# Final token-output stage of layer 1: half-by-half products for the second token tile, and a three-way split of its last add and store

A Trainium2 kernel in raw Bass, reviewed for correctness before it was run.

## The reference

~~~python
import math
import jax, jax.numpy as jnp
from jax import lax
import numpy as np
D_MODEL = 1024
BATCH = 1
SEQ = 256
DEPTH = 1
CHUNK = 64
N_META = 16
BLOCK = math.gcd(N_META, CHUNK)
N_MIXERS = 2
N_LAYERS_A = (DEPTH + N_MIXERS - 1) // N_MIXERS
N_LAYERS_B = DEPTH // N_MIXERS
EPS = 1e-6
D_FF = 2816
A_HEADS = 8
A_DK = D_MODEL // 2 // A_HEADS
A_DV = D_MODEL // A_HEADS
A_CONV = 4
A_QK = A_HEADS * A_DK
A_V = A_HEADS * A_DV
A_COLS = 2 * A_QK + 2 * A_V + 2 * A_HEADS
B_HEADS = 8
B_DK = 128
B_DV = D_MODEL // B_HEADS
B_F = B_HEADS * B_DK
B_I = B_HEADS * B_DV
B_COLS = 2 * B_F + 2 * B_I
def rmsnorm(x, g):
    xf = x.astype(jnp.float32)
    y = xf * lax.rsqrt(jnp.mean(xf * xf, axis=-1, keepdims=True) + EPS)
    return (y * g.astype(jnp.float32)).astype(x.dtype)
def swiglu(x, w_in, w_out):
    gu = x @ w_in
    return (jax.nn.silu(gu[..., :D_FF]) * gu[..., D_FF:]) @ w_out
def causal_conv(x, w, b):
    kw, c = w.shape
    y = lax.conv_general_dilated(x, w[:, None, :].astype(x.dtype), window_strides=(1,),
                                 padding=[(kw - 1, 0)], dimension_numbers=('NWC', 'WIO', 'NWC'),
                                 feature_group_count=c)
    return y + b.astype(y.dtype)
def to_blocks(x):
    bsz, t = x.shape[0], x.shape[1]
    x = x.reshape((bsz, t // BLOCK, BLOCK) + x.shape[2:])
    return jnp.swapaxes(jnp.moveaxis(x, 1, 0), 2, 3)
def from_blocks(x):
    nb, bsz, h, l, d = x.shape
    x = jnp.moveaxis(jnp.swapaxes(x, 2, 3), 0, 1)
    return x.reshape(bsz, nb * l, h * d)
def mlstm_scan(q, k, v, ig, lf):
    _, bsz, nh, l, dk = q.shape
    dv = v.shape[-1]
    causal = jnp.tril(jnp.ones((l, l), dtype=bool))
    def step(carry, xs):
        c_prev, n_prev, m_prev = carry
        qb, kb, vb, ib, fb = xs
        bcum = jnp.cumsum(fb, axis=-1)
        dmat = jnp.where(causal, bcum[..., :, None] - bcum[..., None, :] + ib[..., None, :], -jnp.inf)
        g_inter = bcum + m_prev[..., None]
        m = jnp.maximum(g_inter, jnp.max(dmat, axis=-1))
        w_intra = jnp.exp(dmat - m[..., None])
        w_inter = jnp.exp(g_inter - m)
        s = jnp.einsum('bhld,bhsd->bhls', qb, kb) * w_intra
        num = jnp.einsum('bhls,bhsv->bhlv', s, vb) + w_inter[..., None] * jnp.einsum('bhvd,bhld->bhlv', c_prev, qb)
        den = jnp.sum(s, axis=-1) + w_inter * jnp.einsum('bhd,bhld->bhl', n_prev, qb)
        hb = num / jnp.maximum(jnp.abs(den), jnp.exp(-m))[..., None]
        b_last = bcum[..., -1]
        g_state = b_last[..., None] - bcum + ib
        m_new = jnp.maximum(b_last + m_prev, jnp.max(g_state, axis=-1))
        w_s = jnp.exp(g_state - m_new[..., None])
        decay = jnp.exp(b_last + m_prev - m_new)
        c_new = decay[..., None, None] * c_prev + jnp.einsum('bhsv,bhsd->bhvd', vb * w_s[..., None], kb)
        n_new = decay[..., None] * n_prev + jnp.einsum('bhs,bhsd->bhd', w_s, kb)
        return (c_new, n_new, m_new), hb
    init = (jnp.zeros((bsz, nh, dv, dk), jnp.float32), jnp.zeros((bsz, nh, dk), jnp.float32),
            jnp.zeros((bsz, nh), jnp.float32))
    _, hs = lax.scan(step, init, (q, k, v, ig, lf))
    return hs
def hgrn2_scan(q, k, v, lf):
    _, bsz, nh, l, dk = q.shape
    dv = v.shape[-1]
    causal = jnp.tril(jnp.ones((l, l), dtype=bool))
    def step(s_prev, xs):
        qb, kb, vb, fb = xs
        bcum = jnp.cumsum(fb, axis=-2)
        rel = jnp.where(causal[:, :, None], bcum[..., :, None, :] - bcum[..., None, :, :], -jnp.inf)
        a = jnp.sum(qb[..., :, None, :] * jnp.exp(rel) * kb[..., None, :, :], axis=-1)
        o = jnp.einsum('bhls,bhsv->bhlv', a, vb) + jnp.einsum('bhld,bhdv->bhlv', qb * jnp.exp(bcum), s_prev)
        b_last = bcum[..., -1, :]
        s_new = jnp.exp(b_last)[..., None] * s_prev + jnp.einsum(
            'bhsd,bhsv->bhdv', kb * jnp.exp(b_last[..., None, :] - bcum), vb)
        return s_new, o
    _, os_ = lax.scan(step, jnp.zeros((bsz, nh, dk, dv), jnp.float32), (q, k, v, lf))
    return os_
def mlstm_mixer(u, w_in, conv_w, conv_b, gate_b, w_out):
    bsz, t, _ = u.shape
    z = u @ w_in
    qk = jax.nn.silu(causal_conv(z[..., :2 * A_QK], conv_w, conv_b))
    v = z[..., 2 * A_QK:2 * A_QK + A_V]
    og = z[..., 2 * A_QK + A_V:2 * A_QK + 2 * A_V]
    gates = z[..., 2 * A_QK + 2 * A_V:].astype(jnp.float32) + gate_b.astype(jnp.float32)
    q = qk[..., :A_QK].reshape(bsz, t, A_HEADS, A_DK).astype(jnp.float32) * (A_DK ** -0.5)
    k = qk[..., A_QK:].reshape(bsz, t, A_HEADS, A_DK).astype(jnp.float32)
    v = v.reshape(bsz, t, A_HEADS, A_DV).astype(jnp.float32)
    ig = gates[..., :A_HEADS]
    lf = jax.nn.log_sigmoid(gates[..., A_HEADS:])
    hs = mlstm_scan(to_blocks(q), to_blocks(k), to_blocks(v), to_blocks(ig), to_blocks(lf))
    y = from_blocks(hs).astype(u.dtype) * jax.nn.sigmoid(og)
    return y @ w_out
def hgrn2_mixer(u, w_in, f_bias, lower_bound, g_norm, w_out):
    bsz, t, _ = u.shape
    z = u @ w_in
    q = jax.nn.silu(z[..., :B_F])
    fpre = z[..., B_F:2 * B_F].astype(jnp.float32) + f_bias.astype(jnp.float32)
    i_in = z[..., 2 * B_F:2 * B_F + B_I]
    g = z[..., 2 * B_F + B_I:]
    lf = jnp.logaddexp(jnp.log(lower_bound), jnp.log1p(-lower_bound) + jax.nn.log_sigmoid(fpre))
    k = (1.0 - lower_bound) * jax.nn.sigmoid(-fpre)
    q = q.reshape(bsz, t, B_HEADS, B_DK).astype(jnp.float32)
    k = k.reshape(bsz, t, B_HEADS, B_DK)
    lf = lf.reshape(bsz, t, B_HEADS, B_DK)
    v = i_in.reshape(bsz, t, B_HEADS, B_DV).astype(jnp.float32)
    o = hgrn2_scan(to_blocks(q), to_blocks(k), to_blocks(v), to_blocks(lf))
    y = from_blocks(o).astype(u.dtype) * jax.nn.sigmoid(g)
    return rmsnorm(y, g_norm) @ w_out
def first_inputs(seed: int = 0) -> dict:
    key = jax.random.key(seed)
    ks = jax.random.split(key, 16)
    f32 = jnp.float32
    x = jax.random.normal(ks[0], (BATCH, SEQ, D_MODEL), f32)
    meta_tokens = jax.random.normal(ks[1], (N_META, D_MODEL), f32)
    norm_gains = 1.0 + 0.1 * jax.random.normal(ks[2], (DEPTH, 6, D_MODEL), f32)
    ffn_w_in = jax.random.normal(ks[3], (DEPTH, 2, D_MODEL, 2 * D_FF), f32) * D_MODEL ** -0.5
    ffn_w_out = jax.random.normal(ks[4], (DEPTH, 2, D_FF, D_MODEL), f32) * D_FF ** -0.5
    a_w_in = jax.random.normal(ks[5], (N_LAYERS_A, D_MODEL, A_COLS), f32) * D_MODEL ** -0.5
    a_conv_w = jax.random.normal(ks[6], (N_LAYERS_A, A_CONV, 2 * A_QK), f32) * A_CONV ** -0.5
    a_conv_b = 0.01 * jax.random.normal(ks[7], (N_LAYERS_A, 2 * A_QK), f32)
    i_bias = 0.1 * jax.random.normal(ks[8], (N_LAYERS_A, A_HEADS), f32)
    f_bias_a = jnp.linspace(3.0, 6.0, A_HEADS, dtype=f32)[None, :] + 0.1 * jax.random.normal(ks[9], (N_LAYERS_A, A_HEADS), f32)
    a_gate_b = jnp.concatenate([i_bias, f_bias_a], axis=-1)
    a_w_out = jax.random.normal(ks[10], (N_LAYERS_A, A_V, D_MODEL), f32) * A_V ** -0.5
    b_w_in = jax.random.normal(ks[11], (N_LAYERS_B, D_MODEL, B_COLS), f32) * D_MODEL ** -0.5
    b_f_bias = 0.1 * jax.random.normal(ks[12], (N_LAYERS_B, B_F), f32)
    b_lb_raw = 0.5 * jax.random.normal(ks[13], (DEPTH, B_F), f32)
    b_g_norm = 1.0 + 0.1 * jax.random.normal(ks[14], (N_LAYERS_B, B_I), f32)
    b_w_out = jax.random.normal(ks[15], (N_LAYERS_B, B_I, D_MODEL), f32) * B_I ** -0.5
    return {'x': x, 'meta_tokens': meta_tokens, 'norm_gains': norm_gains, 'ffn_w_in': ffn_w_in,
            'ffn_w_out': ffn_w_out, 'a_w_in': a_w_in, 'a_conv_w': a_conv_w, 'a_conv_b': a_conv_b,
            'a_gate_b': a_gate_b, 'a_w_out': a_w_out, 'b_w_in': b_w_in, 'b_f_bias': b_f_bias,
            'b_lb_raw': b_lb_raw, 'b_g_norm': b_g_norm, 'b_w_out': b_w_out}
def first_block(x, meta_tokens, norm_gains, ffn_w_in, ffn_w_out, a_w_in, a_conv_w, a_conv_b, a_gate_b,
              a_w_out, b_w_in, b_f_bias, b_lb_raw, b_g_norm, b_w_out):
    bsz = x.shape[0]
    meta = jnp.broadcast_to(meta_tokens[None].astype(x.dtype), (bsz, N_META, D_MODEL))
    h = jnp.concatenate([meta, x], axis=1)
    sm = jax.nn.softmax(b_lb_raw.astype(jnp.float32), axis=0)
    lb_all = jnp.cumsum(sm, axis=0) - sm[0]
    for i in range(DEPTH):
        gn = norm_gains[i]
        h = h + 0.5 * rmsnorm(swiglu(rmsnorm(h, gn[0]), ffn_w_in[i, 0], ffn_w_out[i, 0]), gn[1])
        u = rmsnorm(h, gn[2])
        j = i // N_MIXERS
        if i % N_MIXERS == 0:
            y = mlstm_mixer(u, a_w_in[j], a_conv_w[j], a_conv_b[j], a_gate_b[j], a_w_out[j])
        else:
            y = hgrn2_mixer(u, b_w_in[j], b_f_bias[j], lb_all[i], b_g_norm[j], b_w_out[j])
        h = h + rmsnorm(y, gn[3])
        h = h + 0.5 * rmsnorm(swiglu(rmsnorm(h, gn[4]), ffn_w_in[i, 1], ffn_w_out[i, 1]), gn[5])
    return h[:, N_META:]
DEPTH_2 = 2
HEAD_DIM = 64
N_ATT_HEADS = 8
ATT_WIDTH = N_ATT_HEADS * HEAD_DIM
N_CONV_GROUPS = 8
CONV_WIDTH = 512
MIX_WIDTH = ATT_WIDTH + CONV_WIDTH
IN_COLS = 4 * ATT_WIDTH + 4 * CONV_WIDTH
CONV_K = 3
DILATED_CONFIGS = ((128, 1), (512, 4), (2048, 16))
NUM_BUCKETS = 32
MAX_DISTANCE = 1024
Q_BLOCK = 128
def rms_norm(x, g):
    xf = x.astype(jnp.float32)
    y = xf * lax.rsqrt(jnp.mean(xf * xf, axis=-1, keepdims=True) + EPS)
    return (y * g.astype(jnp.float32)).astype(x.dtype)
def dilated_offsets(window, dilation):
    half = window // (2 * dilation)
    return jnp.arange(-half, half + 1, dtype=jnp.int32) * dilation
def t5_bucket(rel):
    nb = NUM_BUCKETS // 2
    max_exact = nb // 2
    ret = jnp.where(rel > 0, nb, 0)
    n = jnp.abs(rel)
    nf = jnp.maximum(n, 1).astype(jnp.float32)
    large = max_exact + (jnp.log(nf / max_exact) / math.log(MAX_DISTANCE / max_exact)
                         * (nb - max_exact)).astype(jnp.int32)
    large = jnp.minimum(large, nb - 1)
    return ret + jnp.where(n < max_exact, n, large)
def dilated_attention(q, k, v, rel_bias):
    B, S, H, hd = q.shape
    qf = (q.astype(jnp.float32) * (hd ** -0.5)).transpose(0, 2, 1, 3)
    kf = k.astype(jnp.float32).transpose(0, 2, 1, 3)
    vf = v.astype(jnp.float32).transpose(0, 2, 1, 3)
    offsets = [dilated_offsets(w, d) for (w, d) in DILATED_CONFIGS]
    biases = [rel_bias.astype(jnp.float32)[t5_bucket(o)].T for o in offsets]
    def block(n):
        start = n * Q_BLOCK
        qb = lax.dynamic_slice_in_dim(qf, start, Q_BLOCK, axis=2)
        pos = start + jnp.arange(Q_BLOCK, dtype=jnp.int32)
        lses, outs = [], []
        for off, bias in zip(offsets, biases):
            idx = pos[:, None] + off[None, :]
            valid = (idx >= 0) & (idx < S)
            idx = jnp.clip(idx, 0, S - 1)
            kg = jnp.take(kf, idx, axis=2)
            vg = jnp.take(vf, idx, axis=2)
            s = jnp.einsum('bhqd,bhqmd->bhqm', qb, kg) + bias[None, :, None, :]
            s = jnp.where(valid[None, None], s, -jnp.inf)
            lse = jax.nn.logsumexp(s, axis=-1)
            p = jnp.exp(s - lse[..., None])
            outs.append(jnp.einsum('bhqm,bhqmd->bhqd', p, vg))
            lses.append(lse)
        w = jax.nn.softmax(jnp.stack(lses, axis=0), axis=0)
        return jnp.sum(w[..., None] * jnp.stack(outs, axis=0), axis=0)
    o = lax.map(block, jnp.arange(S // Q_BLOCK, dtype=jnp.int32))
    return o.transpose(1, 0, 3, 2, 4).reshape(B, S, H * hd)
def short_conv(z, w):
    zp = jnp.pad(z, ((0, 0), (1, 1), (0, 0)))
    return zp[:, :-2] * w[0] + zp[:, 1:-1] * w[1] + zp[:, 2:] * w[2]
def second_inputs(seed: int = 0) -> dict:
    key = jax.random.key(seed)
    ks = jax.random.split(key, 10)
    f32 = jnp.float32
    x = jax.random.normal(ks[0], (BATCH, SEQ, D_MODEL), f32)
    c = jax.random.normal(ks[1], (BATCH, D_MODEL), f32)
    w_ada = jax.random.normal(ks[2], (DEPTH_2, D_MODEL, 3 * D_MODEL), f32) * (0.5 * D_MODEL ** -0.5)
    b_ada = jax.random.normal(ks[3], (DEPTH_2, 3 * D_MODEL), f32) * 0.02
    pre_norm_g = 1.0 + 0.05 * jax.random.normal(ks[4], (DEPTH_2, D_MODEL), f32)
    w_in = jax.random.normal(ks[5], (DEPTH_2, D_MODEL, IN_COLS), f32) * (D_MODEL ** -0.5)
    conv_w = jax.random.normal(ks[6], (DEPTH_2, CONV_K, CONV_WIDTH), f32) * (CONV_K ** -0.5)
    rel_bias = jax.random.normal(ks[7], (NUM_BUCKETS, N_ATT_HEADS), f32) * 0.5
    w_out = jax.random.normal(ks[8], (DEPTH_2, MIX_WIDTH, D_MODEL), f32) * (MIX_WIDTH ** -0.5)
    post_norm_g = 1.0 + 0.05 * jax.random.normal(ks[9], (DEPTH_2, D_MODEL), f32)
    return {"x": x, "c": c, "w_ada": w_ada, "b_ada": b_ada, "pre_norm_g": pre_norm_g,
            "w_in": w_in, "conv_w": conv_w, "rel_bias": rel_bias, "w_out": w_out,
            "post_norm_g": post_norm_g}
def second_block(x, c, w_ada, b_ada, pre_norm_g, w_in, conv_w, rel_bias, w_out, post_norm_g):
    B, S, _ = x.shape
    A, Cw = ATT_WIDTH, CONV_WIDTH
    c_act = jax.nn.silu(c)
    for l in range(DEPTH_2):
        mod = c_act @ w_ada[l] + b_ada[l]
        shift, scale, gate = jnp.split(mod, 3, axis=-1)
        h = rms_norm(x, pre_norm_g[l]) * (1.0 + scale[:, None, :]) + shift[:, None, :]
        proj = h @ w_in[l]
        q = proj[..., 0:A].reshape(B, S, N_ATT_HEADS, HEAD_DIM)
        k = proj[..., A:2 * A].reshape(B, S, N_ATT_HEADS, HEAD_DIM)
        v = proj[..., 2 * A:3 * A].reshape(B, S, N_ATT_HEADS, HEAD_DIM)
        g_att = proj[..., 3 * A:4 * A]
        o0 = 4 * A
        u = proj[..., o0:o0 + Cw]
        b_gate = proj[..., o0 + Cw:o0 + 2 * Cw]
        c_gate = proj[..., o0 + 2 * Cw:o0 + 3 * Cw]
        g_conv = proj[..., o0 + 3 * Cw:o0 + 4 * Cw]
        att = dilated_attention(q, k, v, rel_bias).astype(h.dtype) * jax.nn.silu(g_att)
        cnv = b_gate * short_conv(c_gate * u, conv_w[l]) * jax.nn.silu(g_conv)
        mix = jnp.concatenate([att, cnv], axis=-1) @ w_out[l]
        x = x + gate[:, None, :] * rms_norm(mix, post_norm_g[l])
    return x
def setup_inputs(seed=0):
    out = dict(first_inputs(seed))
    for name, value in second_inputs(seed + 1).items():
        if name != "x":
            out[name + "_2"] = value
    return out
def reference(
    x, meta_tokens, norm_gains, ffn_w_in, ffn_w_out, a_w_in, a_conv_w, a_conv_b, a_gate_b,
    a_w_out, b_w_in, b_f_bias, b_lb_raw, b_g_norm, b_w_out, c_2, w_ada_2, b_ada_2, pre_norm_g_2,
    w_in_2, conv_w_2, rel_bias_2, w_out_2, post_norm_g_2,
):
    x = first_block(
        x, meta_tokens, norm_gains, ffn_w_in, ffn_w_out, a_w_in, a_conv_w, a_conv_b, a_gate_b,
        a_w_out, b_w_in, b_f_bias, b_lb_raw, b_g_norm, b_w_out,
    )
    return second_block(
        x, c_2, w_ada_2, b_ada_2, pre_norm_g_2, w_in_2, conv_w_2, rel_bias_2, w_out_2,
        post_norm_g_2,
    )
_drawn_inputs = setup_inputs
def setup_inputs(seed=0):
    import zlib
    import numpy as np
    out = dict(_drawn_inputs(seed))
    spreads = {}
    factors = {'a_conv_b': 3.932, 'rel_bias_2': 3.425, 'post_norm_g_2': 4.11}
    for name, (base, spread) in spreads.items():
        noise = np.random.default_rng([zlib.crc32(name.encode()), seed]).standard_normal(out[name].shape)
        drawn = base * np.exp(spread * noise) if base else spread * noise
        out[name] = __import__('jax').numpy.asarray(drawn.astype(out[name].dtype))
    for name, factor in factors.items():
        out[name] = (out[name] * factor).astype(out[name].dtype)
    return out
~~~

## The kernel before

This version passed the check below.

Parts that the change does not touch are left out, as marked.

~~~python
from contextlib import ExitStack
from functools import partial
import numpy as np
import concourse.bass as bass
from concourse import mybir
F32 = mybir.dt.float32
F32R = mybir.dt.float32r
ALU = mybir.AluOpType
ACT = mybir.ActivationFunctionType
AX_X = mybir.AxisListType.X
P = 128
D = 1024
KT = D // P
S = 256
NMETA = 16
T = S + NMETA
DFF = 2816
NF = DFF // P
NH = 8
EPS = 1e-6
NEG = -1.0e30
CH = 1024
NB_FFN = 2 * NF + NF
NB_A = 25 + 8
NB_L = 40
NCHUNK = 2 * NB_FFN + NB_A + 2 * NB_L
NADA = 48
V_NG = 0
V_CW = V_NG + 48
V_CB = V_CW + 32
V_BADA = V_CB + 8
V_PRE = V_BADA + 48
V_POST = V_PRE + 16
V_CW2 = V_POST + 16
V_C = V_CW2 + 24
V_GB = V_C + 8
NVEC = V_GB + 2
C_ID = 0
C_ONE = C_ID + 128
C_MASK = C_ONE + 128
C_E3 = C_MASK + 272
C_FOLD = C_E3 + 8
NCONST = C_FOLD + 128
# ... lines 44 to 49 left out
def shape_constants():
# ... lines 51 to 57 left out
    c[:, C_FOLD:C_FOLD + 128] = np.tile(np.eye(32), (4, 4))
# ... lines 59 to 64 left out
class Eng:
# ... lines 66 to 77 left out
    def quiet(self, fn, *after):
        self.wait(*after)
        self.ops.append((fn, None))
    def dma(self, fn, mark, *after):
        self.wait(*after)
        self.ops.append((fn, (mark[0], 16)))
# ... lines 84 to 92 left out
def build(nc, xT, wst, wada, vec, cst, tab, rb, outT):
    ctx = ExitStack()
    with ctx:
        def sb(name, shape, dt=F32, c=ctx):
            return c.enter_context(nc.sbuf_tensor(name, shape, dt))
        def sem(name):
            return ctx.enter_context(nc.semaphore(name))
        NRAW, NW, NADR = 5, 5, 3
# ... lines 101 to 131 left out
        ps = ctx.enter_context(nc.psum_tensor("ps", [P, 8, 512], F32))
# ... lines 133 to 142 left out
        drt = nc.dram_tensor("bias_rows", [NH, 512], F32)
# ... lines 144 to 177 left out
        def take():
# ... lines 179 to 182 left out
            return b
        def tile_products(out, c, kt, x1, x2, first, last, mark):
            o = (kt % 8) * P
            a, b = w1[:, c % NW, o:o + P], w2[:, c % NW, o:o + P]
# ... lines 187 to 190 left out
        HB = 3
# ... lines 192 to 313 left out
        SUM_Y, SUM_G, SUM_C = (0, 2, 4), (1, 3, 5), (0, 1, 2)
        def column_sums(bank, src, n, w, cols, first, last, *after):
            pe.wait(*after, free[bank] if first else None)
            tt = sum_tiles(n)
# ... lines 318 to 323 left out
        W_ONE, W_TWO = (0, 1), (1, 2)
# ... lines 325 to 452 left out
        def normalise(n, off, gain, shift, r_mark, h_marks, extra=None, step=None, bank=6):
            out = []
            for k in range(KT):
# ... lines 456 to 458 left out
                m = dve(partial(nc.vector.scalar_tensor_tensor,
                    tmp[:, i, 0:n], hT[:, k, off:off + n], gain(k), ps[:, bank, 0:n], ALU.mult, ALU.mult),
                    r_mark, h_marks[k], tmpr[i], extra)
                last = m
                if shift is None:
                    a = act(partial(nc.scalar.copy, u1[:, k, 0:n], tmp[:, i, 0:n]), m, ustate["use"])
                    out.append((k, i, a, None))
                else:
                    a = act(partial(nc.scalar.activation, u1[:, k, 0:n], tmp[:, i, 0:n], ACT.Identity,
                                                                  bias=shift(k)), m, ustate["use"])
                    out.append((k, i, a, shift(k)))
                um1[k] = a
                if k >= 1:
                    low(out, n)
            free[bank] = last
            low(out, n)
            return None
        def add_and_normalise(n, off, ygm, hm, gain, shift, extra=None, eps_of=None, fill=None):
            r1, r2 = rms_pair(n, eps_of, fill)
            mul, res = {}, {}
            def scaled(k):
                if k < KT:
                    mul[k] = dve(partial(nc.vector.tensor_tensor, yg[:, k, 0:n], yg[:, k, 0:n], ps[:, 6, 0:n],
                                         ALU.mult), r1, ygm[k])
                    if k == KT - 1:
                        free[6] = mul[k]
            def added(k):
                if k < KT:
                    eng, e = (dve, nc.vector) if k in (0, 4) else (pool, nc.gpsimd)
                    res[k] = eng(partial(e.tensor_tensor, hT[:, k, off:off + n], hT[:, k, off:off + n],
                                         yg[:, k, 0:n], ALU.add), mul[k], hm[k])
            def step(k):
                if k == 0:
# ... lines 492 to 497 left out
        def add_and_weigh(n, off, ygm, hm, gain):
            r1, m1, mc = rms_first(n, None)
            mul, res, scale = {}, {}, {}
            def scaled(k):
                mul[k] = dve(partial(nc.vector.tensor_tensor, yg[:, k, 0:n], yg[:, k, 0:n], ps[:, 6, 0:n], ALU.mult),
                             r1, ygm[k])
                eng, e = (dve, nc.vector) if k in (0, 1, 4) else (pool, nc.gpsimd)
                res[k] = eng(partial(e.tensor_tensor, hT[:, k, off:off + n], hT[:, k, off:off + n], yg[:, k, 0:n],
                                     ALU.add), mul[k], hm[k])
            scaled(0)
            for k in range(KT):
                if k < KT - 1:
                    scaled(k + 1)
                h, u = hT[:, k, off:off + n], u1[:, k, 0:n]
                um1[k] = act(partial(nc.scalar.mul, u, h, gain(k)), res[k], ustate["use"])
                um[k] = dve(partial(nc.vector.scalar_tensor_tensor, u2[:, k, 0:n], h, gain(k), u.bitcast(F32),
                                    ALU.mult, ALU.subtract), um1[k])
                if k == 1:
                    scale["pow"], m = rms_second(n, m1, mc)
                    dve(partial(nc.vector.tensor_scalar, eps0[:, 0:2], msh[:, 0:2], EPS, None, ALU.mult), m)
            free[6] = mul[KT - 1]
            def spread_scale(i):
                if i == KT // 2:
# ... lines 521 to 523 left out
        def low(out, n):
            k, i, a, s = out.pop(0)
            if s is None:
                m = dve(partial(nc.vector.tensor_tensor, u2[:, k, 0:n], tmp[:, i, 0:n],
                                                        u1[:, k, 0:n].bitcast(F32), ALU.subtract), a)
            else:
                m = dve(partial(nc.vector.scalar_tensor_tensor, u2[:, k, 0:n], tmp[:, i, 0:n], s,
                                                               u1[:, k, 0:n].bitcast(F32), ALU.add,
                                                               ALU.subtract), a)
            tmpr[i] = m
            um[k] = m
        first, r0 = {}, tmp[:, 2, :]
        def first_input(k):
            g = vc[:, V_NG + k:V_NG + k + 1]
            um1[k] = act(partial(nc.scalar.mul, u1[:, k, :], hT[:, k, :], g), m_x[k], m_vec)
            um[k] = dve(partial(nc.vector.scalar_tensor_tensor, u2[:, k, :], hT[:, k, :], g,
                                u1[:, k, :].bitcast(F32), ALU.mult, ALU.subtract), um1[k], m_x[k], m_vec)
        first_pooled = 5
        def first_square(k):
# ... lines 543 to 547 left out
            if k < first_pooled:
                sqr[i] = first["acc"] = pool(partial(nc.gpsimd.tensor_tensor, sqa[:, 0, :], sqa[:, 0, :],
                                                     sq[:, i, :], ALU.add), q, first["acc"])
            elif k == first_pooled:
# ... lines 552 to 561 left out
        def first_scale():
            m = state["early"] = column_sums(7, sqa[:, 0, :], T, W_ONE, SUM_Y, True, True, first["all"], m_wts)
            m = dve(partial(nc.vector.tensor_scalar, sst[:, 0:2], ps[:, 7, 0:4:2], EPS, None, ALU.add), m)
            m = dve(partial(nc.vector.tensor_scalar, sst[0:16, 2:3], ps[0:16, 7, 4:5], EPS, None, ALU.add))
# ... lines 566 to 568 left out
            dve(partial(nc.vector.tensor_scalar, eps0[:, 0:3], sst[:, 0:3], EPS, None, ALU.mult))
            first["pow"] = state["pow"] = pool(partial(nc.gpsimd.tensor_tensor, rst[:, 0:3], sst[:, 0:3],
                                                       eps3[:, 0:3], ALU.pow), m, m_eps)
        def first_spread():
            m = state["bc"] = spread(6, T, rst, first["pow"])
            first["r"] = free[6] = dve(partial(nc.vector.tensor_copy, r0, ps[:, 6, 0:T]), m)
        load()
        m_vec = sp.dma(partial(nc.sync.dma_start, vc[:, :], vec), (s_in[2], 16))
        for q in range(4):
            load_x(q)
        load()
        load()
        m_cst = sp.dma(partial(nc.sync.dma_start, cs[:, 0:C_MASK], cst[:, 0:C_MASK]), (s_in[0], 16))
        m_eps = pool(partial(nc.gpsimd.memset, eps3[:, :], -0.5))
        m_dz = dve(partial(nc.vector.tensor_copy, dz[:, :], eps3[:, 0:1].broadcast_to([P, 256])), m_eps)
        for one in (msh, sums):
            m_sst = pool(partial(nc.gpsimd.memset, one[:, :], 1.0))
        m_sst = pool(partial(nc.gpsimd.memset, sst[:, :], 1.0))
        pool(partial(nc.gpsimd.tensor_tensor, rst[:, :], sst[:, :], eps3[:, :], ALU.pow), m_sst, m_eps)
        dve.wait(m_sst)
        m_th = act(partial(nc.scalar.activation, tmp[:, 0, 0:8], vc[:, V_C:V_C + 8], ACT.Tanh, scale=0.5), m_vec)
        m_t = dve(partial(nc.vector.scalar_tensor_tensor, tmp[:, 1, 0:8], tmp[:, 0, 0:8], 1.0, vc[:, V_C:V_C + 8],
                                                         ALU.add, ALU.mult), m_th, m_vec)
        m_cact = dve(partial(nc.vector.tensor_scalar, cact[:, :], tmp[:, 1, 0:8], 0.5, None, ALU.mult), m_t)
        for i, g in enumerate((1, 5)):
            m_gh = dve(partial(nc.vector.tensor_scalar, gh[:, 8 * i:8 * i + 8],
                                                                vc[:, V_NG + 8 * g:V_NG + 8 * g + 8],
                                                                0.5, None, ALU.mult))
        tmpr[0] = tmpr[1] = m_cact
        dve(partial(nc.vector.memset, wts[:, :], 1.0 / D))
        m_wts = dve(partial(nc.vector.memset, wts[:, 1:2], 2.0 / D), (dve.sem, dve.n))
        W_MIX = 6
# ... lines 601 to 617 left out
        tb, brow = btf[0:NH, 0:512], btf[0:NH, 512:1024]
        m_msk = sp.dma(partial(nc.sync.dma_start, cs[:, C_MASK:C_FOLD], cst[:, C_MASK:C_FOLD]), (s_msk, 16))
        m_fold = sp.dma(partial(nc.sync.dma_start, cs[:, C_FOLD:NCONST], cst[:, C_FOLD:NCONST]), (s_fold, 16))
        m_tb = sp.dma(partial(nc.sync.dma_start, tb, tab), (s_in[3], 16))
        m_rb = sp.dma(partial(nc.sync.dma_start, rbs[:, :], rb), (s_in[4], 16))
        bucket = bucket_of(np.arange(-255, 256))
        steps = [0] + [i for i in range(1, 511) if bucket[i] != bucket[i - 1]] + [512]
        def bias_rows():
            pool.wait(m_tb, m_rb)
            for a, e in zip(steps[:-1], steps[1:]):
                j = int(bucket[a])
                m = pool(partial(nc.gpsimd.tensor_scalar, brow[:, a:e], tb[:, a:e], rbs[:, j:j + 1], None, ALU.add))
            dst = bass.AP(tensor=drt, offset=0, ap=[[512, NH], [1, 512]])
            br_m["d"] = sp.dma(partial(nc.sync.dma_start, dst, brow), (s_in[5], 16), m)
        def bias_tile(h, w):
            src = bass.AP(tensor=drt, offset=512 * h, ap=[[1, P], [1, 384]])
            return sp.dma(partial(nc.sync.dma_start, Bt[:, h, :], src), (s_in[5], 32 + 16 * h), w)
        br_m = {}
        def first_blocks(x1, x2):
# ... lines 637 to 639 left out
            for c in range(2):
# ... lines 641 to 645 left out
                for kt in range(KT):
                    pe.quiet(f(w1, c, kt, x1, start=kt == 0, stop=False), um1[kt])
                    if not c:
                        dense(1)
                for last in range(2):
                    if last == c:
                        pe.wait(split[c])
                    for kt in range(KT):
                        e = last == 1 and kt == KT - 1
                        if last == c:
                            g = f(w2, c, kt, x1, start=False, stop=e)
                        else:
# ... lines 658 to 660 left out
                done_chunk(c, m)
                out.append((b, m))
            def sums():
                pe.wait(m_cst)
                first_scale()
            first_sums()
            out.append(block(x1, x2, T, sums, ahead=2))
            out.append(block(x1, x2, T, first_spread, KT - 4, 3))
            return out
        def layer_gains(l):
# ... lines 671 to 680 left out
        def ffn(n, gh_of, guard, hm, off, gw, hook=None):
# ... lines 682 to 684 left out
            sb_acc[n] = sb(f"acc_{n}", [P, 3072], F32, fx)
            sb_adr.append(sb(f"adr_{n}", [P, NADR, CH], F32, fx))
            hf = sb(f"hf_{n}", [P, 2, n], F32, fx)
            si = sb(f"si_{n}", [P, 2, n], F32, fx)
            fx.close()
            x1, x2 = u1[:, :, 0:n], u2[:, :, 0:n]
            pend = []
            hfr, sir, early = [None, None], [None, None], []
            zg = tmp[:, 0:2, :]
            hmk = {}
            acc = sb_acc[n]
            act.wait(guard)
            dve.wait(guard)
            sp.wait(guard)
            for _ in range(NADR):
                ada_load()
            def finish():
                j, m = pend.pop(0)
                i = j % 2
                a = act(partial(nc.scalar.copy, h1[:, j, :], hf[:, i, :]), m)
                hmk[j] = hfr[i] = dve(partial(nc.vector.tensor_tensor, h2[:, j, :], hf[:, i, :],
                                                                 h1[:, j, :].bitcast(F32), ALU.subtract), a)
            if n == T:
                dense(34)
                early.extend(first_blocks(x1, x2))
            else:
                head(x1, x2, n, um1, um, hook=hook, nb=4)
            for j in range(NF):
# ... lines 713 to 715 left out
                if n == T and j == 8:
                    bias_rows()
                bg, mg = early.pop(0) if early else block(x1, x2, n)
                bu, mu = early.pop(0) if early else block(x1, x2, n)
                z = free[bg] = dve(partial(nc.vector.tensor_tensor, zg[:, i, 0:n], ps[:, bg, 0:n], r0[:, 0:n],
                                           ALU.mult), mg, first["r"], sir[i])
                if n == S and j < 2:
                    advance(st["use"] + 1 + j)
                s = sir[i] = act(partial(nc.scalar.activation, si[:, i, :], zg[:, i, 0:n], ACT.Silu), z, hfr[i])
                m = free[bu] = dve(partial(nc.vector.tensor_tensor, hf[:, i, :], si[:, i, :], ps[:, bu, 0:n],
                                                                   ALU.mult), s, mu, hfr[i])
                pend.append((j, m))
                if len(pend) > 1:
                    finish()
# ... lines 730 to 756 left out
        SW = sb("SW", [P, 4, 640], F32, ax)
# ... lines 758 to 776 left out
        act.wait((dve.sem, dve.n))
        pool.wait(pe_done, (act.sem, act.n), (dve.sem, dve.n))
        pool(partial(nc.gpsimd.memset, Vs[:, 2, :, :], 0.0))
        pool(partial(nc.gpsimd.memset, SW[:, :, 256:368], 0.0))
        m_pad = pool(partial(nc.gpsimd.memset, SW[:, :, 512:640], 0.0))
        m_pad = pool(partial(nc.gpsimd.memset, Vs[:, :, :, 128:129], 2.0), (pool.sem, pool.n))
        head(x1, x2, T, um1, um)
        b, m = block(x1, x2, T)
# ... lines 785 to 793 left out
        def v_transpose(h, mv):
            i = h % 2
            bt = take() if h >= NH - 2 else 4 + i
            pe.wait(mv, free[bt])
            for j, (a, e) in enumerate(tok_tiles(T)):
                f = (partial(nc.tensor.transpose, ps[0:e - a, bt, 128 * j:128 * j + 128],
                                                               vT[:, i, a:e], ident))
# ... lines 801 to 833 left out
        for j in range(8):
            i, t0, f0 = j % 2, 12 if j < 4 and not ready else 0, 16 if j < 4 else 0
            b, m = block(x1[:, :, t0:T], x2[:, :, t0:T], T - t0)
            z = act(partial(nc.scalar.copy, zp[:, i, 3 + t0:3 + T], ps[:, b, 0:T - t0]), m, zr[i], mz)
            c = free[b] = act(partial(nc.scalar.mul, cv[:, i, f0:T], ps[:, b, f0 - t0:T - t0], cw(3, j)), m, cvr[i])
            for tap in range(3):
                c = dve(partial(nc.vector.scalar_tensor_tensor, cv[:, i, f0:T], zp[:, i, f0 + tap:T + tap], cw(tap, j),
# ... lines 841 to 843 left out
            if pend_v:
                v_transpose(*pend_v.pop())
            mv = free[b] = act(partial(nc.scalar.copy, vT[:, i, :], ps[:, b, 0:T]), m, vr[i])
            if 2 <= j < 6:
                log_gates(j - 2)
            qkm[j] = cvr[i] = act(partial(nc.scalar.activation, qk[:, j, f0:T], cv[:, i, f0:T], ACT.Silu,
                                          bias=vc[:, V_CB + j:V_CB + j + 1]), c)
            pend_v.append((j, mv))
            br_m["w"] = bias_tile(j, br_m["d"])
        m_a, m_nM = gm["a"], gm["nM"]
# ... lines 854 to 857 left out
        pe.wait(m_a, free[6], gm["m"])
        for j, (a, e) in enumerate(tok_tiles(T)):
            mt = pe(partial(nc.tensor.transpose, ps[0:e - a, 6, 8 * j:8 * j + 8], t1[:, a:e],
                            cs[0:8, C_ID:C_ID + 8]))
# ... lines 862 to 870 left out
        COL = [(0, 0, 0, 256, 128), (368, 368, 112, 256, 128), (256, 624, 240, 256, 16)]
        swr, swm, yw, num, ytr = [None] * 4, {}, {}, {}, [None] * 3
        dve.wait(m_msk)
        def weights(k):
# ... lines 875 to 879 left out
            pe.wait(free[5], free[7], qkm[k], qkm[4 + k])
            for j, (o, _, ta, te, np_) in enumerate(COL):
                for e in range(2):
                    hp, b = 64 * e, 5 + 2 * e
# ... lines 884 to 887 left out
            for e in range(2):
                h, i = 2 * k + e, (2 * k + e) % 4
                for j, (_, c, ta, te, np_) in enumerate(COL):
                    mw = dve(partial(nc.vector.tensor_tensor, SW[0:np_, i, c:c + te - ta],
                                     ps[0:np_, 4, S * e + ta:S * e + te],
                                     mk[0:np_, 16 + ta - 128 * j:16 + te - 128 * j], ALU.add), mb, swr[i], m_pad)
                for j, (_, c, ta, te, np_) in enumerate(COL):
                    w = SW[0:np_, i, c:c + te - ta]
                    me[e] = act(partial(nc.scalar.activation, w, w, ACT.Exp, bias=acol[0:np_, j, h:h + 1]), mw, m_ac)
            free[4] = mw
            for e in range(2):
                h, i, b = 2 * k + e, (2 * k + e) % 4, 5 + 2 * e
                for j, (o, c, ta, te, np_) in enumerate(COL):
                    w = SW[0:np_, i, c:c + te - ta]
                    swm[h] = free[b] = dve(partial(nc.vector.scalar_tensor_tensor, w, ps[0:np_, b, o:o + te - ta],
                                                   0.125, w, ALU.mult, ALU.mult), ms, me[e])
        def sums_over_keys(h):
            i, i2, b = h % 4, h % 3, (take() if h < NH - 2 else 5 + 2 * (h % 2))
            pe.wait(swm[h], Vm[h], free[b])
            for t, parts in enumerate(((0, 256), (128, 384, 512))):
                for j, c in enumerate(parts):
                    mn = pe(partial(nc.tensor.matmul, ps[:, b, 130 * t:130 * t + 129], SW[:, i, c:c + 128],
                                    Vs[:, j, h, 0:129], start=j == 0, stop=j == len(parts) - 1,
# ... lines 911 to 917 left out
            for t in range(2):
                m = act(partial(nc.scalar.mul, ytm[:, i2, t, :], ps[:, b, 130 * t:130 * t + 128],
                                den[:, i2, 2 + t:3 + t]), m, ytr[i2])
            num[h] = free[b] = m
        def output(h):
# ... lines 923 to 927 left out
            m = free[6] = dve(partial(nc.vector.scalar_tensor_tensor, og[:, h, :], og[:, h, :], 1.0, ps[:, 6, 0:S],
                                      ALU.add, ALU.mult), m, ogm[h])
            a = act(partial(nc.scalar.copy, y1[:, h, :], og[:, h, :]), m)
            pend_y.append((h, a))
            yw1[h] = a
            if len(pend_y) > 1:
# ... lines 934 to 937 left out
                                ALU.subtract), a)
        pend_y, yw1 = [], {}
        gate_block(0)
        weights(0)
        gate_block(1)
        v_transpose(*pend_v.pop())
        for h in range(NH):
            if h < NH - 2:
                gate_block(h + 2)
            if 0 < h < NH - 2:
                output(h - 1)
            sums_over_keys(h)
            if h % 2 == 0 and h < NH - 2:
                weights(h // 2 + 1)
        ustate["use"] = swr[3]
        ygm = {}
        def outputs_between(i):
            if i in (1, 2, 4):
                output((5, 6, 7)[i // 2])
            elif i == 5:
                low_y()
                advance(st["use"] + 1)
        def evac_mix(gain, ygm, paired=True):
            def evac(j, b, mk_):
                free[b] = ygm[j] = evac_tile(ps[:, b, 0:S], S, 16, j, gain(j), None, mk_, paired)
            return evac
        row_of_tiles(KT, KT, y1, y2, S, evac_mix(vg(3), ygm), (yw1, yw, range(KT), outputs_between, False))
        hm, hook = add_and_weigh(S, 16, ygm, hm, vg(4))
        guard = (pe.sem, pe.n)
        ygm = ffn(S, lambda j: gh[:, 8 + j:9 + j], guard, hm, 16, w_ffn[1], hook)
        ygf = yg[:, :, :].rearrange("p k t -> p (k t)")
        grow = sq[:, :, :].rearrange("p k t -> p (k t)")[:, 0:D]
        last = {}
        def gain_rows(half):
            b = take()
            pe.wait(m_G[1], free[b])
            for j in range(4):
                k = 4 * half + j
                m = pe(partial(nc.tensor.transpose, ps[:, b, 128 * j:128 * j + 128],
                               GP2[:, 1, k:k + 1].broadcast_to([P, P]), ident))
            last["g"] = free[b] = act(partial(nc.scalar.copy, grow[:, 512 * half:512 * half + 512], ps[:, b, :]), m)
        def token_outputs(m1, m2, mx1, mx, hm):
            order = (0, 1, 2, 4, 5, 6, 3, 7)
            bank = [[take(), take()] for _ in range(2)]
            done = {}
            def products(i, c, t):
                kt = order[i]
                pe.wait(mx1[kt], mx[kt])
                x, y = m1[:, kt, 128 * t:128 * t + 128], m2[:, kt, 128 * t:128 * t + 128]
                for hf in range(2):
                    a, b = w1[:, c % NW, 512 * hf:512 * hf + 512], w2[:, c % NW, 512 * hf:512 * hf + 512]
                    out = ps[:, bank[t][hf], :]
                    if i == 0:
                        pe.wait(free[bank[t][hf]])
                    pe.quiet(partial(nc.tensor.matmul, out, x, a, start=i == 0, stop=False))
                    pe.quiet(partial(nc.tensor.matmul, out, x, b, start=False, stop=False))
                    done[t, hf] = pe(partial(nc.tensor.matmul, out, y, a, start=False, stop=i == KT - 1))
                return done[t, 1]
            def rows_of_h(t):
                for k in range(KT):
                    b = 4 + 2 * t + k // 4
                    if k % 4 == 0:
                        pe.wait(free[b], m_cst)
                    last["h", t] = pe(partial(nc.tensor.transpose, ps[:, b, 128 * (k % 4):128 * (k % 4) + 128],
                                              hT[:, k, 16 + 128 * t:144 + 128 * t], ident), hm[k])
            st4 = sums[:, 0:4]
            def finish(t):
                gy = [ygf[:, 1024 * t + 512 * hf:1024 * t + 512 * hf + 512] for hf in range(2)]
                q = []
                for hf in range(2):
                    q.append(act(partial(nc.scalar.activation, gy[hf], ps[:, bank[t][hf], :], ACT.Square, scale=1.0 / 32,
                                         accum_out=st4[:, 2 * t + hf:2 * t + hf + 1]), done[t, hf]))
                def weighed(hf):
                    return dve(partial(nc.vector.tensor_tensor, gy[hf], ps[:, bank[t][hf], :],
                                       grow[:, 512 * hf:512 * hf + 512], ALU.mult), q[hf], last["g"])
                weighed(0)
                m = dve(partial(nc.vector.scalar_tensor_tensor, sst[:, t:t + 1], st4[:, 2 * t:2 * t + 1], EPS,
                                st4[:, 2 * t + 1:2 * t + 2], ALU.add, ALU.add), q[1], state.get("pow"))
                g = weighed(1)
                m = state["pow"] = pool(partial(nc.gpsimd.tensor_tensor, rst[:, t:t + 1], sst[:, t:t + 1],
                                                eps3[:, t:t + 1], ALU.pow), m, m_eps, state.get("bc"))
                dve.wait(g, m)
                for hf in range(2):
                    m = dve(partial(nc.vector.scalar_tensor_tensor, gy[hf], gy[hf], rst[:, t:t + 1],
                                    ps[:, 4 + 2 * t + hf, :], ALU.mult, ALU.add), last["h", t])
                    n_ = 2 * t + hf + 1
                    m = sp.dma(partial(nc.sync.dma_start, outT[128 * t:128 * t + 128, 512 * hf:512 * hf + 512], gy[hf]),
                               (s_out, 16 * n_), m)
                return m
            early = KT - NW
            for i in range(early):
                c = chunk()
                products(i, c, 0)
                done_chunk(c, products(i, c, 1))
            cc = []
            for i in range(early, KT):
                cc.append(chunk())
                products(i, cc[-1], 0)
            rows_of_h(0)
            finish(0)
            for i, c in enumerate(cc):
                products(early + i, c, 1)
            rows_of_h(1)
            return finish(1)
        def layer(l, ygm, hm):
            g_dve, g_act = (dve.sem, dve.n), (act.sem, act.n)
            hm = add_and_normalise(S, 16, ygm, hm, lambda k: G2[:, l, k:k + 1],
                                   lambda k: mod[:, 24 * l + k:24 * l + k + 1], m_G[l],
                                   None if l else eps0, gain_rows if l else None)
            if l == 0:
                m_G[1] = layer_gains(1)
            ygm = {}
            lx = ExitStack()
            qk = sb(f"qk{l}", [P, 8, S], F32, lx)
            Vt = sb(f"Vt{l}", [P, 2, 512], F32, lx)
            sg = sb(f"sg{l}", [P, 4, S], F32, lx)
            Sb = sb(f"Sb{l}", [P, 4, 2, S], F32, lx)
            PT = sb(f"PT{l}", [P, 2, 2, S], F32, lx)
            st_ = sb(f"st{l}", [P, 4, 6], F32, lx)
            at = sb(f"at{l}", [P, 2, S], F32, lx)
            cu = sb(f"cu{l}", [P, S + 2], F32, lx)
            cw_ = sb(f"cw{l}", [P, 5, S], F32, lx)
            m1 = sb(f"m1{l}", [P, 8, S], F32R, lx)
            m2 = sb(f"m2{l}", [P, 8, S], F32R, lx)
            lx.close()
            g = (pe.sem, pe.n)
            pool.wait(g, g_dve, g_act)
            act.wait(g, g_dve)
            dve.wait(g, g_act)
            x1, x2 = u1[:, :, 0:S], u2[:, :, 0:S]
            qm, ex, nrm, ptm, mx, mx1 = {}, {}, {}, {}, {}, {}
            head(x1, x2, S, um1, um, nb=4)
            for j in range(8):
                b, m = block(x1, x2, S)
                qm[j] = free[b] = act(partial(nc.scalar.copy, qk[:, j, :],
                                              ps[:, b, S - 1::-1] if j < 4 else ps[:, b, 0:S]), m)
            pe.wait(free[5], free[6])
            for c4 in range(4):
                c = chunk()
                for kk in range(2):
                    kt = 2 * c4 + kk
                    a, bw = w1[:, c % NW, 512 * kk:512 * kk + 512], w2[:, c % NW, 512 * kk:512 * kk + 512]
                    for tt in range(2):
                        for n_, (xx, ww) in enumerate(((x1, a), (x1, bw), (x2, a))):
                            f = (partial(nc.tensor.matmul,
                                ps[:, 5 + tt, :], xx[:, kt, 128 * tt:128 * tt + 128], ww,
                                start=kt == 0 and n_ == 0, stop=kt == 7 and n_ == 2))
                            end = tt == 1 and n_ == 2 and kk == 1
                            m = pe(f) if end else pe.quiet(f)
                done_chunk(c, m)
            mV = act(partial(nc.scalar.copy, Vt[:, 0, :], ps[:, 5, :]), m)
            mV = act(partial(nc.scalar.copy, Vt[:, 1, :], ps[:, 6, :]), m)
            free[5] = free[6] = mV
            sbr, ptr = [None] * 4, [None, None]
# ... lines 1092 to 1117 left out
            def weights2(k):
                for h in (2 * k, 2 * k + 1):
                    i = h % 4
                    r_ = dve(partial(nc.vector.reciprocal, st_[:, i, 4:6], st_[:, i, 2:4]), ex[h])
                    for t in range(2):
                        nrm[h] = pool(partial(nc.gpsimd.tensor_scalar, Sb[:, i, t, :], Sb[:, i, t, :],
                                              st_[:, i, 4 + t:5 + t], None, ALU.mult), r_)
            def transposes(h):
# ... lines 1126 to 1132 left out
                sbr[i] = mt
                ptm[h] = free[5] = act(partial(nc.scalar.copy, PT[:, h % 2, :, :],
                                                          ps[:, 5, :].rearrange("p (j q) -> p j q", q=S)),
                                   mt, ptr[h % 2])
            def values(k):
# ... lines 1138 to 1143 left out
                ptr[0] = ptr[1] = mo
                dve.wait(mx.get(k - 2))
                m = free[6] = dve(partial(nc.vector.scalar_tensor_tensor,
                    at[:, k % 2, :], sg[:, k, :], 0.5, ps[:, 6, S - 1::-1], ALU.mult, ALU.mult), mo, sgm[k])
                todo.append(partial(split_mix, k, at[:, k % 2, :], m))
            def split_mix(k, src, m):
                a = act(partial(nc.scalar.copy, m1[:, k, :], src), m)
                mx1[k] = a
                mx[k] = pool(partial(nc.gpsimd.tensor_tensor, m2[:, k, :], src, m1[:, k, :].bitcast(F32),
                                     ALU.subtract), a)
                return mx[k]
# ... lines 1155 to 1161 left out
            for at_ in range(21):
# ... lines 1163 to 1183 left out
                if part == 0:
                    cm["u"] = free[b] = act(partial(nc.scalar.copy, cw_[:, 0, :], ps[:, b, 0:S]), m, cm.get("cu"))
                elif part == 1:
                    cm["cu"] = free[b] = dve(partial(nc.vector.tensor_tensor, cu[:, 1:S + 1], cw_[:, 0, :],
                                                     ps[:, b, 0:S], ALU.mult), m, cm["u"], cm.get("t"))
                    m = dve(partial(nc.vector.tensor_scalar, cw_[:, 1, :], cu[:, 0:S], cwt(0), None, ALU.mult),
                            cm["cu"])
# ... lines 1191 to 1194 left out
                elif part == 2:
                    cm["b"] = free[b] = dve(partial(nc.vector.scalar_tensor_tensor, cw_[:, 2, :], cw_[:, 1, :], 0.5,
                                                    ps[:, b, 0:S], ALU.mult, ALU.mult), m, cm["t"], cm.get("x"))
                else:
                    dve.wait(cm.get("p"))
                    wr = silu2(cw_[:, 3, :], b, m, cw_[:, 4, :], wr)
                    m = cm["p"] = pool(partial(nc.gpsimd.tensor_tensor, cw_[:, 2, :], cw_[:, 2, :], cw_[:, 3, :],
                                               ALU.mult), wr, cm["b"])
                    cm["x"] = None
                    todo.append(partial(split_conv, j, m))
            ustate["use"] = (pe.sem, pe.n)
            if l == 1:
# ... lines 1207 to 1211 left out
        _, m = layer(1, ygm, hm)
        sp.wait(m)
        with nc.Block() as blk:
            @blk.sync
            def _(e):
                sp.replay(e)
            @blk.tensor
            def _(e):
# ... lines 1220 to 1224 left out
            def _(e):
                act.replay(e)
            @blk.gpsimd
            def _(e):
                pool.replay(e)
def kernel(x, meta_tokens, norm_gains, ffn_w_in, ffn_w_out, a_w_in, a_conv_w, a_conv_b, a_gate_b, a_w_out,
           b_w_in, b_f_bias, b_lb_raw, b_g_norm, b_w_out, c_2, w_ada_2, b_ada_2, pre_norm_g_2, w_in_2, conv_w_2,
# ... lines 1232 to 1234 left out
    A = np.asarray
# ... lines 1236 to 1256 left out
    for l in range(2):
        w = A(w_in_2)[l]
        parts.append(cols(w[:, 0:1024]))
        parts.append(w[:, 1024:1536].reshape(4, 2, P, 512).transpose(0, 2, 1, 3).reshape(4, P, CH))
        parts.append(cols(w[:, 1536:2048]))
        q = cols(w[:, 2048:4096]).reshape(4, 4, P, CH)
        parts.append(np.stack([q[0], q[2], q[1], q[3]], 1).reshape(16, P, CH))
        if l == 0:
            parts.append(tiles(A(w_out_2)[l]))
        else:
            parts.append(A(w_out_2)[l].reshape(KT, P, D)[[0, 1, 2, 4, 5, 6, 3, 7]])
    wst = np.ascontiguousarray(np.concatenate(parts, 0))
    wada = np.ascontiguousarray(A(w_ada_2).reshape(2 * KT, P, 3, CH).transpose(0, 2, 1, 3).reshape(NADA, P, CH))
# ... lines 1270 to 1283 left out
    aps = [nc.dram_tensor(k, list(v.shape), F32, kind="ExternalInput").ap() for k, v in arrays.items()]
    out = nc.dram_tensor("outT", [S, D], F32, kind="ExternalOutput").ap()
    build(nc, *aps, out)
    r = run_bass_kernel_spmd(nc, [arrays], core_ids=[0])
    return np.ascontiguousarray(r.results[0]["outT"][None])
~~~

## The change

The change shortens the tail of the kernel. For the second tile of 128 tokens, the products of the last five weight chunks run one 512-column half at a time, so the first half reaches ScalarE and VectorE while TensorE still works on the second. The last 256 columns then leave VectorE: ScalarE copies the residual out of PSUM and applies the row scale, and GpSimd does the add. Those columns get a fifth store, and VectorE finishes the other 768 columns in parallel.

~~~diff
--- before.py
+++ after.py
@@ -979,21 +979,21 @@
         def token_outputs(m1, m2, mx1, mx, hm):
             order = (0, 1, 2, 4, 5, 6, 3, 7)
             bank = [[take(), take()] for _ in range(2)]
             done = {}
-            def products(i, c, t):
+            def products(i, c, t, halves=(0, 1)):
                 kt = order[i]
                 pe.wait(mx1[kt], mx[kt])
                 x, y = m1[:, kt, 128 * t:128 * t + 128], m2[:, kt, 128 * t:128 * t + 128]
-                for hf in range(2):
+                for hf in halves:
                     a, b = w1[:, c % NW, 512 * hf:512 * hf + 512], w2[:, c % NW, 512 * hf:512 * hf + 512]
                     out = ps[:, bank[t][hf], :]
                     if i == 0:
                         pe.wait(free[bank[t][hf]])
                     pe.quiet(partial(nc.tensor.matmul, out, x, a, start=i == 0, stop=False))
                     pe.quiet(partial(nc.tensor.matmul, out, x, b, start=False, stop=False))
                     done[t, hf] = pe(partial(nc.tensor.matmul, out, y, a, start=False, stop=i == KT - 1))
-                return done[t, 1]
+                return done.get((t, 1))
             def rows_of_h(t):
                 for k in range(KT):
                     b = 4 + 2 * t + k // 4
                     if k % 4 == 0:
@@ -1015,15 +1015,24 @@
                                 st4[:, 2 * t + 1:2 * t + 2], ALU.add, ALU.add), q[1], state.get("pow"))
                 g = weighed(1)
                 m = state["pow"] = pool(partial(nc.gpsimd.tensor_tensor, rst[:, t:t + 1], sst[:, t:t + 1],
                                                 eps3[:, t:t + 1], ALU.pow), m, m_eps, state.get("bc"))
+                scaled_ = []
+                if t:
+                    hq = tmp[:, 3, 0:256]
+                    act(partial(nc.scalar.copy, hq, ps[:, 4 + 2 * t + 1, 256:512]), last["h", t], tmpr[3])
+                    scaled_.append(act(partial(nc.scalar.mul, gy[1][:, 256:512], gy[1][:, 256:512], rst[:, t:t + 1]), g, m))
                 dve.wait(g, m)
-                for hf in range(2):
-                    m = dve(partial(nc.vector.scalar_tensor_tensor, gy[hf], gy[hf], rst[:, t:t + 1],
-                                    ps[:, 4 + 2 * t + hf, :], ALU.mult, ALU.add), last["h", t])
+                for hf, (a, e) in enumerate(((0, 512), (0, 256 if t else 512))):
+                    m = dve(partial(nc.vector.scalar_tensor_tensor, gy[hf][:, a:e], gy[hf][:, a:e], rst[:, t:t + 1],
+                                    ps[:, 4 + 2 * t + hf, a:e], ALU.mult, ALU.add), last["h", t])
                     n_ = 2 * t + hf + 1
-                    m = sp.dma(partial(nc.sync.dma_start, outT[128 * t:128 * t + 128, 512 * hf:512 * hf + 512], gy[hf]),
-                               (s_out, 16 * n_), m)
+                    m = sp.dma(partial(nc.sync.dma_start, outT[128 * t:128 * t + 128, 512 * hf + a:512 * hf + e],
+                                       gy[hf][:, a:e]), (s_out, 16 * n_), m)
+                if t:
+                    m = pool(partial(nc.gpsimd.tensor_tensor, gy[1][:, 256:512], gy[1][:, 256:512], hq, ALU.add),
+                             scaled_[0])
+                    m = sp.dma(partial(nc.sync.dma_start, outT[128:256, 768:1024], gy[1][:, 256:512]), (s_out, 16 * 5), m)
                 return m
             early = KT - NW
             for i in range(early):
                 c = chunk()
@@ -1034,10 +1043,11 @@
                 cc.append(chunk())
                 products(i, cc[-1], 0)
             rows_of_h(0)
             finish(0)
-            for i, c in enumerate(cc):
-                products(early + i, c, 1)
+            for hf in range(2):
+                for i, c in enumerate(cc):
+                    products(early + i, c, 1, (hf,))
             rows_of_h(1)
             return finish(1)
         def layer(l, ygm, hm):
             g_dve, g_act = (dve.sem, dve.n), (act.sem, act.n)
~~~

## The check

The check is the build for the chip, then a run in the instruction-level simulator with its race detector on. The run must end, and the outputs must be finite and agree with the reference within bounds. The ways it can end:

A. it passes
B. a data race: two accesses to the same memory (SBUF, PSUM or DRAM) that nothing orders, a PSUM bank conflict among them
C. a semaphore race: a wait that different increments can meet, or an increment or clear that is not ordered with a wait and can change what the wait sees
D. deadlock or hang: instructions wait on each other for ever, whether the build finds the cycle, the simulator stops, or the run times out
E. NaN or inf turns up in an output or on the way
F. wrong values: finite, but they differ from the reference by more than the check allows
G. a read of memory that was never written or still holds another tile's data, or an access out of bounds
H. the build refuses the kernel: no space, an operand or instruction that the hardware rules do not allow, or a check of the builder such as low-precision accumulation
I. the chip stops the program with an error

## The review, before the run

**PSUM bank 7, read by two engines.** For `t == 1` the residual rows are in banks 6 and 7. ScalarE reads `ps[:, 4 + 2 * t + 1, 256:512]`, and VectorE reads `ps[:, 7, 0:256]` in its second pass. Both wait for `last["h", t]`, so both follow the transposes that fill the bank. Nothing orders the two reads against each other: VectorE's `dve.wait(g, m)` reaches back to `q[1]`, but the copy comes after `q[1]`.

The bytes are disjoint and both accesses are reads, so the values cannot be harmed by ordering. The Trainium skill's PSUM page does count simultaneous reads of one bank and quadrant as a collision.

In time they are far apart:
- The copy needs about (172+256)/1.2 ≈ 360 ns from the later of `q[1]` and `last["h",1]`.
- VectorE must first finish the 512-column pass on bank 6, about (120+512)/0.96 ≈ 660 ns. That pass waits on the same transposes, and also on `weighed(1)`, which itself takes about 660 ns after `q[1]`.
- The copy is therefore over before VectorE opens bank 7.

Only a detector that demands ordering of same-bank reads would object. This is the place that deserves the least trust.

**`hq = tmp[:, 3, 0:256]`.** The allocation of `tmp` and `tmpr` is not shown, so a fourth slot is assumed. Slots 0, 1 and 2 appear in the visible code.
- Earlier `normalise` readers are covered by `tmpr[3]`.
- Other layer work leads through `mx`, the products and `done` into the squares ahead of the copy on ScalarE.
- The reader is GpSimd's add, which waits for `scaled_[0]`. That is a later mark on the same in-order engine, so it covers the copy too.
- 256 fits the row of 272, and the bytes are written before they are read.

**`gy[1][:, 256:512]`.** The writers in order are the Square output, `weighed(1)` after `q[1]`, ScalarE's scaling after `g, m`, and GpSimd's add after `scaled_[0]`. The store comes last and waits on that add. VectorE's second pass and the fourth store touch only columns 0:256.

**`rst[:, t:t+1]`.** The GpSimd power produces `m`. ScalarE waits for `m` directly, and VectorE through `dve.wait(g, m)`.

**Products.** With `halves=(0, 1)` the early trips and tile 0 are unchanged. For tile 1 the five retained chunks are walked twice. They are the last chunks and were not released with `done_chunk` before either; five fits `NW` = 5.
- Each half has its own bank. It starts at `i == 0` in the early loop and stops at `i == KT - 1`.
- The order of additions within a half is unchanged.
- `done[1, 0]` now comes earlier. The Square and `weighed(0)` on that bank overlap TensorE writes to the other half's bank only.
- `done.get((t, 1))` is used as a mark only where both halves ran.

**Counts.** Tile 0 stores at marks 16 and 32; tile 1 at 48, 64 and 80. That is five DMAs of 16 each. The returned mark is `(s_out, 16 * 5)`, and `sp.wait(m)` waits for the full 80. No intermediate value is waited on, so no other increment can satisfy a wait.

**Deadlock.** ScalarE runs the squares, copy and scaling. VectorE runs two weighings, the small sum and two adds. GpSimd runs the power, then the add. The power waits for VectorE's sum, the scaling waits for the power and `weighed(1)`, and the add waits for the scaling. Nothing on VectorE waits for the scaling or the add, so there is no cycle.

**Indices.** Bank 7 holds k = 4..7, which is columns 512..1023, so 256:512 of it is 768..1023. `gy[1]` covers the same span, and the stores cover 0:512, 512:768 and 768:1024 once each. For `t == 0` the ranges reduce to the old full halves.

**Operand rules.** GpSimd touches only SBUF. `nc.scalar.mul` with a [P, 1] scale is already used for `ytm`, and in-place activation is already used for the Exp on `w`.

**Numerics.** It is the same fp32 product and sum, now with a separate rounding point at most. No new NaN source appears.

Chances: A 72%, B 17%, C 1%, D 1%, E 1%, F 2%, G 3%, H 2%, I 1%.

Forecast: A

## The result

The version failed with a data race.

~~~text
PsumBankConflict: PSUM bank conflict (core 0): DVE READ(ps) and the earlier Activation READ(ps) both use PSUM bank 7, partitions 0-31, and nothing orders them: the earlier instruction is Activation instruction #667 and engine DVE is only synchronized with Activation instructions through #666. Two engines may not access one 2048-byte PSUM bank within the same 32-partition quadrant at the same time, reads included and whether or not their bytes overlap (here partitions 0-127 on Activation and 0-127 on DVE): the bank is one single-ported RAM per partition and the hardware does not arbitrate. On trn2 the NEFF runs to completion and NRT reports TRAINIUM_NC_ERROR_TYPE_PSUM_COLLISION (NRT_EXEC_COMPLETED_WITH_ERR, code 1004), a colliding read can return corrupted data and a colliding Activation or DVE write is mostly dropped; measured for every pairing of a PE write, an Activation read or write and a DVE read or write in one block, clean across quadrants and across banks. Order the two with a semaphore wait, or put them on different banks. (neuron-cc's scheduler fences such pairs, in a pass concourse does not run; Tile serializes the accesses to each PSUM bank.)
Prior Instruction I-10951 : ACT TensorCopy wait:S[s_pe]>=588 out=[dt.float32@tmp_set+816:[[1088, 128], [1, 256]]] in=[dt.float32@ps_set+3840:[[4096, 128], [1, 256]]]  update:S[s_act]++1
Current Instruction I-9571 : DVE TensorScalarPtr out=[dt.float32@yg_set+1536:[[2176, 128], [1, 256]]] in=[dt.float32@yg_set+1536:[[2176, 128], [1, 256]], dt.float32@rst_set+1:[[4, 128], [1, 1]], dt.float32@ps_set+3584:[[4096, 128], [1, 256]]] op0=AluOpType.mult reverse0=False op1=AluOpType.add reverse1=False apply_transpose=False is_tensor_scalar_addr=False is_scalar_tensor_tensor=True is_tensor_tensor_scan=False negate_second_output=False  update:S[s_dve]++1
~~~

## The repair

A later version passed the same check. Against the failing version:

~~~diff
--- before.py
+++ after.py
@@ -1010,27 +1010,28 @@
                 def weighed(hf):
                     return dve(partial(nc.vector.tensor_tensor, gy[hf], ps[:, bank[t][hf], :],
                                        grow[:, 512 * hf:512 * hf + 512], ALU.mult), q[hf], last["g"])
                 weighed(0)
                 m = dve(partial(nc.vector.scalar_tensor_tensor, sst[:, t:t + 1], st4[:, 2 * t:2 * t + 1], EPS,
                                 st4[:, 2 * t + 1:2 * t + 2], ALU.add, ALU.add), q[1], state.get("pow"))
                 g = weighed(1)
                 m = state["pow"] = pool(partial(nc.gpsimd.tensor_tensor, rst[:, t:t + 1], sst[:, t:t + 1],
                                                 eps3[:, t:t + 1], ALU.pow), m, m_eps, state.get("bc"))
-                scaled_ = []
+                scaled_, copied = [], None
                 if t:
                     hq = tmp[:, 3, 0:256]
-                    act(partial(nc.scalar.copy, hq, ps[:, 4 + 2 * t + 1, 256:512]), last["h", t], tmpr[3])
+                    copied = act(partial(nc.scalar.copy, hq, ps[:, 4 + 2 * t + 1, 256:512]), last["h", t], tmpr[3])
                     scaled_.append(act(partial(nc.scalar.mul, gy[1][:, 256:512], gy[1][:, 256:512], rst[:, t:t + 1]), g, m))
                 dve.wait(g, m)
                 for hf, (a, e) in enumerate(((0, 512), (0, 256 if t else 512))):
                     m = dve(partial(nc.vector.scalar_tensor_tensor, gy[hf][:, a:e], gy[hf][:, a:e], rst[:, t:t + 1],
-                                    ps[:, 4 + 2 * t + hf, a:e], ALU.mult, ALU.add), last["h", t])
+                                    ps[:, 4 + 2 * t + hf, a:e], ALU.mult, ALU.add), last["h", t],
+                            copied if hf else None)
                     n_ = 2 * t + hf + 1
                     m = sp.dma(partial(nc.sync.dma_start, outT[128 * t:128 * t + 128, 512 * hf + a:512 * hf + e],
                                        gy[hf][:, a:e]), (s_out, 16 * n_), m)
                 if t:
                     m = pool(partial(nc.gpsimd.tensor_tensor, gy[1][:, 256:512], gy[1][:, 256:512], hq, ALU.add),
                              scaled_[0])
                     m = sp.dma(partial(nc.sync.dma_start, outT[128:256, 768:1024], gy[1][:, 256:512]), (s_out, 16 * 5), m)
                 return m
             early = KT - NW
~~~

## Which parts matter

Each of these was run through the same check:

- only the part of the repair at lines 1019 to 1022 (from `scaled_ = []`) of the failing version: failed with a data race, as before

## Why

The cause is that no VectorE wait reaches a new ScalarE instruction, whose mark is thrown away. In `finish(1)` the line `act(partial(nc.scalar.copy, hq, ps[:, 4 + 2 * t + 1, 256:512]), last["h", t], tmpr[3])` reads bank 4 + 2 + 1 = 7. Its return value is not kept, and no later wait in `finish` names this copy.

VectorE then runs the add loop. The pass with `hf == 1` reads `ps[:, 4 + 2 * t + hf, a:e]`, which is bank 7, columns 0:256. Its waits are `dve.wait(g, m)` and `last["h", t]`:

- `g` is VectorE's own `weighed(1)`, and behind it lies `q[1]`, the second Square on ScalarE.
- `m` is GpSimd's power, which waits for VectorE's small sum, and that sum also waits for `q[1]`.
- `last["h", t]` is a TensorE mark. The copy waits for it too, so it cannot come after the copy.

In code order ScalarE runs Square, Square, copy, mul. VectorE is therefore ordered after the second Square and no further. The tool's text agrees: the copy is Activation instruction #667, and VectorE is synchronized only through #666. Reading #666 as `q[1]` is an inference from that order, because the counting code of `Eng` is left out.

The operands in the message fix the pair. A partition of `ps` holds 8 × 512 = 4096 elements. Offset 3840 is 7 × 512 + 256, the copy's source. Offset 3584 is 7 × 512, VectorE's source. `yg_set+1536` is 1024 + 512, which is `gy[1]` for `t == 1`. The output `tmp_set+816` is 3 × 272, row 3 of `tmp`.

The byte ranges are disjoint and both accesses are reads. The rule printed by the tool covers that case: two engines may not use one bank within one 32-partition quadrant at the same time, reads included. Both instructions span partitions 0-127. Before the change only VectorE read these row banks in `finish`, so the pair did not exist.

The repair has two parts. The first keeps the mark, `copied = act(...)`, and starts it as `None`. The second adds `copied if hf else None` to the waits of the VectorE add. The first part was run alone and failed as before, because binding a name adds no wait.

The added wait is what removes the fault, and the first part serves only to give it a value. With it, VectorE's `hf == 1` pass starts after the copy has completed. That is a true ordering on a semaphore, so it cures the conflict and does not merely quiet the check. The wait is skipped at `hf == 0`, where VectorE reads bank 6. At `t == 0` no copy is made and `copied` stays `None`.

The second part alone was not run; by the code it would use a name that is not defined.

The half-by-half products, the fifth store and its count of 80, the scaling on ScalarE and the add on GpSimd are unchanged in the version that passed.

The evidence does not settle how far apart in time the two reads fall, on the simulator or on a chip.

## On a chip

It would do harm only if the two reads overlap in time. The Trainium skill's PSUM page reports that ScalarE and VectorE reads of one bank and quadrant raise the collision error (status 1004) and mostly return wrong data when they overlap, disjoint columns included. No run on a chip is shown, and an estimate from the cost tables puts VectorE's bank 7 read after the copy, so harm is possible but not shown.

## The review in hindsight

The review found the exact pair, said "Nothing orders the two reads against each other", called it the place of least trust, and still gave B 17% and forecast A.

The step that went wrong is to rest the forecast on "The copy is therefore over before VectorE opens bank 7." Estimated durations of 360 and 660 ns took the place of a wait. The next sentence, "Only a detector that demands ordering of same-bank reads would object", describes the check that had been announced: a simulator run with its race detector on, under a choice of answer that named PSUM bank conflicts.

The line "so the values cannot be harmed by ordering" holds for either order of the two reads, but not for an overlap. The rule cited in the same paragraph comes with measurements in which colliding reads return wrong data.

The code showed the outcome before any run: the result of `act(partial(nc.scalar.copy, hq, ...` is discarded, and neither `dve.wait(g, m)` nor `last["h", t]` reaches past `q[1]` on ScalarE. Missing order was already proved there, and timing could not repair it.

The assumed fourth slot of `tmp` was right: the message shows offset 816 and a row of 1088, four rows of 272.

## What to carry to other kernels

When a change moves part of a PSUM read to another engine, list every engine that touches that bank and find the wait that orders each pair, even where all of them only read and their columns differ. A discarded completion mark can mean that no wait reaches that instruction, so look for such calls first. Estimated durations are not an ordering: the race detector looks for a wait. Keeping a mark changes nothing until some wait uses it, as the partial run showed.
